# A change to a kernel

A Trainium2 kernel in raw Bass. Each change is traced through the code before it is run; then its result is given, and at the end why.

## The inputs

From the reference program:

~~~python
D_MODEL = 1024
BATCH = 1
SEQ = 256
DEPTH = 1
DEC_BATCH = 8
DEC_SEQ = 1
PAST_LEN = 1024
PAGE_SIZE = 128
R_HEADS = 4
R_DK = 128
R_DV = 256
R_CHUNK = 128
A_HEADS = 8
A_DH = 128
MOBA_BLOCK = 256
MOBA_TOPK = 3
Q_CHUNK = 64
ROPE_THETA = 10000.0
N_GROUPS = 4
EXPERTS_PER_GROUP = 8
N_EXPERTS = N_GROUPS * EXPERTS_PER_GROUP
D_EXPERT = 256
TOP_K_INNER = 2
EPS = 1e-6
R_QK_W = R_HEADS * R_DK
R_V_W = R_HEADS * R_DV
A_W = A_HEADS * A_DH
D_IN = 2 * R_QK_W + 2 * R_V_W + 3 * A_W + 2 * D_MODEL
kernel_name = 'retention_moba_hier_moe_step'
_drawn_inputs = setup_inputs
def setup_inputs(seed: int = 0) -> dict:
    key = jax.random.key(seed)
    ks = jax.random.split(key, 20)
    n_pages = PAST_LEN // PAGE_SIZE
    n_used = DEC_BATCH * n_pages
    n_pool = (n_used * 5 + 3) // 4
    perm = jax.random.permutation(ks[0], n_pool)
    page_table = perm[:n_used].reshape(DEC_BATCH, n_pages).astype(jnp.int32)
    f32 = jnp.float32
    nrm = lambda k, shape, s: jax.random.normal(k, shape, f32) * s
    return {
        'x_prompt': nrm(ks[1], (BATCH, SEQ, D_MODEL), 1.0),
        'x_sample': nrm(ks[2], (DEC_BATCH, DEC_SEQ, D_MODEL), 1.0),
        'cache_k': nrm(ks[3], (DEPTH, n_pool, PAGE_SIZE, A_HEADS, A_DH), 1.0),
        'cache_v': nrm(ks[4], (DEPTH, n_pool, PAGE_SIZE, A_HEADS, A_DH), 1.0),
        'state_ret': nrm(ks[5], (DEPTH, DEC_BATCH, R_HEADS, R_DK, R_DV), 0.1),
        'page_table': page_table,
        'norm_mix': 1.0 + nrm(ks[6], (DEPTH, D_MODEL), 0.02),
        'w_in': nrm(ks[7], (DEPTH, D_MODEL, D_IN), D_MODEL ** -0.5),
        'w_ret_o': nrm(ks[8], (DEPTH, R_V_W, D_MODEL), R_V_W ** -0.5),
        'w_att_o': nrm(ks[9], (DEPTH, A_W, D_MODEL), A_W ** -0.5),
        'w_o': nrm(ks[10], (DEPTH, D_MODEL, D_MODEL), D_MODEL ** -0.5),
        'norm_ffn': 1.0 + nrm(ks[11], (DEPTH, D_MODEL), 0.02),
        'w_router_group': nrm(ks[12], (DEPTH, D_MODEL, N_GROUPS), D_MODEL ** -0.5),
        'b_router_group': nrm(ks[13], (DEPTH, N_GROUPS), 0.01),
        'w_router_expert': nrm(ks[14], (DEPTH, D_MODEL, N_GROUPS, EXPERTS_PER_GROUP), D_MODEL ** -0.5),
        'b_router_expert': nrm(ks[15], (DEPTH, N_GROUPS, EXPERTS_PER_GROUP), 0.01),
        'w_gate': nrm(ks[16], (DEPTH, N_EXPERTS, D_MODEL, D_EXPERT), D_MODEL ** -0.5),
        'w_up': nrm(ks[17], (DEPTH, N_EXPERTS, D_MODEL, D_EXPERT), D_MODEL ** -0.5),
        'w_down': nrm(ks[18], (DEPTH, N_EXPERTS, D_EXPERT, D_MODEL), D_EXPERT ** -0.5),
        'norm_final': 1.0 + nrm(ks[19], (D_MODEL,), 0.02),
    }
def setup_inputs(seed=0):
    import zlib
    import numpy as np
    out = dict(_drawn_inputs(seed))
    spreads = {}
    factors = {'b_router_group': 8.0, 'b_router_expert': 5.99, 'norm_final': 2.826}
    for name, (base, spread) in spreads.items():
        noise = np.random.default_rng([zlib.crc32(name.encode()), seed]).standard_normal(out[name].shape)
        drawn = base * np.exp(spread * noise) if base else spread * noise
        out[name] = __import__('jax').numpy.asarray(drawn.astype(out[name].dtype))
    for name, factor in factors.items():
        out[name] = (out[name] * factor).astype(out[name].dtype)
    return out
~~~

## The kernel

This version passes the check below. Parts that the changes do not touch are left out, as marked.

~~~python
from contextlib import ExitStack
import numpy as np
import concourse.bass as bass
from concourse import mybir
from concourse.alu_op_type import AluOpType as ALU
ACT = mybir.ActivationFunctionType
AX = mybir.AxisListType
F32 = mybir.dt.float32
I32 = mybir.dt.int32
P = 128
DM = 1024
KT = DM // P
S = 256
NB = 8
T = S + NB
RH, RDV = 4, 256
AH, DH = 8, 128
# ... lines 18 to 20 left out
G, EPG = 4, 8
NE = G * EPG
DE = 256
FB = DE // P
CAP = 32
# ... lines 26 to 32 stand in the diff
BIG = 1.0e30
NOWHERE = 4096
SETS = 7
EPS = 1e-6
TOPK = 3
ROWS = (P, P, NB)
_WIDTHS = [("ident", P), ("ones", P), ("upper", P), ("causal", 3 * P), ("rmask", RH * P), ("rdec", RH * P),
           ("kdec", RH), ("rope", 2 * T), ("diag", NB * NB), ("own", AH), ("spread", NB * AH), ("edge", EDGES), ("slot", CAP),
           ("order", NE), ("val", 6), ("tile", XT), ("before", 16), ("after", 16)]
# ... lines 42 to 46 left out
def shape_constants():
# ... lines 48 to 71 left out
    put("tile", np.tile(np.arange(XT), (P, 1)))
# ... lines 73 to 75 left out
    put("before", np.tile((m < n).reshape(1, -1), (P, 1)))
    put("after", np.tile((m > n).reshape(1, -1), (P, 1)))
    put("spread", np.repeat(np.eye(NB), AH, 1), NB)
    return c
LD = [float(np.log(1.0 - 2.0 ** (-5.0 - h))) for h in range(RH)]
RING = 6
# ... lines 82 to 84 left out
N_O = DM // UC
# ... lines 86 to 97 left out
AT = {u: i for i, u in enumerate(UNITS)}
# ... lines 99 to 125 left out
def build(nc, x_prompt, x_sample, cache_k, cache_v, state_ret, page_table, norm_mix, w_in, w_ret_o, w_att_o,
# ... lines 127 to 129 left out
    with ctx:
# ... lines 131 to 134 left out
        def sem(name):
# ... lines 136 to 140 left out
        ring = [ring_all[:, i, :] for i in range(RING)]
# ... lines 142 to 144 left out
        gain = sb("gain", [P, DM])
# ... lines 146 to 149 left out
        xs = sb("xs", [P, 3, DM])
# ... lines 151 to 153 left out
        zdec_all = sb("zdec", [P, 4096])
# ... lines 155 to 172 left out
        st = sb("st", [P, 16])
# ... lines 174 to 217 left out
        down_of = lambda e: last_down if e == NE - 1 else down_w[e % SETS]
        xgT = [gain[:, 512 * i:512 * (i + 1)] for i in range(2)]
# ... lines 220 to 223 left out
        h2n = (gain, rows_a, rows_b)
        fbuf = [ring[i][:, 0:DM] for i in range(4)]
        fsam, fsq = ring[4][0:NB, 0:DM], ring[4][0:NB, DM:2 * DM]
        qrow, krow = zdec[:, 0:DM], zdec[:, DM:2 * DM]
# ... lines 228 to 230 left out
        texp_i = sb("texp_i", [1, XT + 1], I32)
# ... lines 232 to 248 left out
        onA, onB, xB = small(P, 6, CAP), small(P, 6, NE), small(P, 6, XT)
        xA = onA
        posE, wE, xBw, selx = small(P, 3, NE), small(P, 3, NE), small(P, 6, XT), prod
        dest, wrap, xbase = small(P, NT), small(P, NT), small(P, NE)
        xcnt, xtmp, xcnt_b = small(NE, 1), small(NE, 1), small(NE, P)
        xcum, xt2, xexp = small(1, NE), small(1, NE), small(1, XT + 1)
        assert r_at[0] <= 2048
        zps = [pb(f"zps{i}", [P, 512]) for i in range(2)]
        nps = [pb(f"nps{i}", [P, 512]) for i in range(2)]
        bps = pb("bps", [P, 1024])
        mps = pb("mps", [P, 1024])
        accs = [bps, mps]
# ... lines 261 to 264 left out
        (s_x, s_const, s_tab, s_router_in) = map(sem, ("x_in", "const_in", "page_table_in", "router_in"))
        s_ident, s_gT, s_wre, h_sq, h_rs, h_row = map(sem, ("ident_in", "gain_column_in", "router_expert_in", "h_square", "h_rsqrt", "h_root_row"))
        slot_in = [sem(f"slot_in{i}") for i in range(RING)]
        v_soon_in = [sem(f"v_soon_in{i}") for i in range(V_SOON)]
        k_in = [sem(f"k_in{i}") for i in range(KRING)]
        v_used, page_done, dve, acts = map(sem, ("v_used", "page_done", "dve_chain", "act_chain"))
        h_ready, hT_ps, hT_done = map(sem, ("h_ready", "hT_ps", "hT_done"))
        z_ready, zt_done, n_ready, n_done = map(sem, ("z_ready", "zt_done", "n_ready", "n_done"))
        z_free = [sem(f"z_free{i}") for i in range(2)]
        rope_done, pchain = map(sem, ("rope_done", "pool_chain"))
        q_out, v_out = map(sem, ("q_rows_out", "v_rows_out"))
        qb_in = [sem(f"qb_in{i}") for i in range(2)]
        vb_in = [[sem(f"vb_in{i}{c}") for c in range(2)] for i in range(2)]
        out_done = sem("out_done")
        a_S, a_P, a_PT, a_PTc, a_O, a_Oc, a_mx, a_ex = map(sem, (
            "a_S", "a_P", "a_PT", "a_PTc", "a_O", "a_Oc", "a_mx", "a_ex"))
        r_B, r_Bc, r_Bs, r_qd, r_C, r_fin, r_N, r_X, r_Xc, r_silu, r_st = map(sem, (
            "r_B", "r_Bc", "r_Bs", "r_qd", "r_C", "r_fin", "r_N", "r_X", "r_Xc", "r_silu", "r_st"))
        r_root = sem("r_root")
        d_S, d_O, d_mul, d_N, d_X, d_Xc, d_qm = map(sem, (
            "d_S", "d_O", "d_mul", "d_N", "d_X", "d_Xc", "d_qm"))
        st_in = [sem(f"st_in{i}") for i in range(3)]
        st_out = [sem(f"st_out{i}") for i in range(3)]
        f_S, f_mx, f_ex, f_P, f_PT, f_PTc, f_att, f_new, f_nT = map(sem, (
            "f_S", "f_mx", "f_ex", "f_P", "f_PT", "f_PTc", "f_att", "f_new", "f_nT"))
        m_done, h2_out, pw_zero, f_vo, f_own = map(sem, ("m_done", "h2_out", "pw_zero", "f_vo", "f_own"))
        x_T, x_Tc, y_T, wr_done, l_T, l_Tc, t_log, h2_root = map(sem, (
            "x_T", "x_T_copied", "y_T", "router_scaled", "logits_T", "logits_T_copied", "t_log", "h2_root"))
        y_sq, t_oh, t_pos, t_lhs, t_idx, t_e2 = map(sem, (
            "y_square", "t_oh", "t_pos", "t_lhs", "t_idx", "t_e2"))
        t_exp, t_tabs = map(sem, (
            "t_exp", "t_tabs"))
        x_in2 = [sem(f"xg_in{i}") for i in range(2)]
        e_T, e_Tc, e_GU, e_sg, e_ac, e_H, e_Hc, e_D, e_Dc = map(sem, (
            "e_T", "e_Tc", "e_GU", "e_sg", "e_ac", "e_H", "e_Hc", "e_D", "e_Dc"))
        e_pick, e_pickT, e_pickTc, e_S, e_Sc, e_C = map(sem, ("e_pick", "e_pickT", "e_pickTc", "e_S", "e_Sc", "e_C"))
        gu_in = [sem(f"gate_up_in{i}") for i in range(SETS)]
        d_in = [sem(f"down_in{i}") for i in range(SETS)]
# ... lines 303 to 309 stand in the diff
            for t in range(2):
                sp.dma_start(xs[:, t, :], x_prompt[0, P * t:P * (t + 1), :]).then_inc(s_x, 16)
            sp.dma_start(xs[0:NB, 2, :], x_sample.rearrange("b s d -> (b s) d")).then_inc(s_x, 16)
            sp.dma_start(ptab[:, :], page_table.rearrange("b n -> (b n)").rearrange("(o n) -> o n", o=1)).then_inc(s_tab, 16)
            def slot_free(n):
# ... lines 315 to 324 left out
            def col_unit(n, w, c, inner):
                src = w.rearrange("(p k) c -> p k c", k=KT) if inner else w.rearrange("(k p) c -> p k c", p=P)
                unit(n, ring[n % RING][:, :].rearrange("p (k c) -> p k c", k=KT), src[:, :, c:c + UC])
# ... lines 328 to 342 left out
            def value_pages(j, out, signal):
                for k in range(2):
                    pid = sp.value_load(ptab[0:1, 2 * j + k:2 * j + k + 1], min_val=0, max_val=NPOOL - 1)
                    sp.dma_start(out[:, DM * k:DM * (k + 1)],
                                 cache_v[0, bass.ds(pid, 1)].rearrange("o s h d -> (o s) (h d)")).then_inc(signal, 16)
            for n, (kind, j) in enumerate(UNITS):
# ... lines 349 to 352 left out
                elif kind == "v":
                    slot_free(n)
                    value_pages(j, ring[n % RING], slot_in[n % RING])
# ... lines 356 to 369 left out
            def gate_up_in(b, e):
                for a, w in enumerate((w_gate, w_up)):
# ... lines 372 to 404 left out
            def next_down(e):
                sp.wait_ge(e_D, 2 * ((e - SETS) // 4 + 1))
                down_in(e % SETS, e)
            downs = SETS
            for e in range(SETS, NE):
                sp.wait_ge(e_GU, e + 1 - SETS)
# ... lines 411 to 416 left out
            sp.wait_ge(e_D, 2 * ((NE - 2 - SETS) // 4 + 1))
            sp.wait_ge(residual_read, 1)
            for half, signals in enumerate((d_in, None)):
                for e in range(NE - 4, NE):
                    sp.dma_start(down_of(e).rearrange("p (f n) -> p f n", f=FB)[:, :, 512 * half:512 * (half + 1)],
                                 w_down[0, bass.ds(e, 1), :, 512 * half:512 * (half + 1)].rearrange("o (f p) n -> p (o f) n", p=P)
                                 ).then_inc(signals[e % SETS] if signals else d_last, 16)
            sp.wait_ge(t_exp, 1)
            extra = sp.value_load(texp_i[0:1, XT:XT + 1], min_val=0, max_val=XT)
            with sp.If(extra > 0):
                with sp.Fori(0, XT // 2) as j:
                    for a in range(2):
# ... lines 429 to 431 left out
                        sp.wait_ge(e_D, j * 4 + (2 * NQUAD + 2 * a))
                        down_in(a, ex)
                sp.wait_ge(e_GU, NE + XT)
            sp.wait_ge(e_GU, NE)
            sp.dma_start(gain[:, :], norm_final.rearrange("(o d) -> o d", o=1).partition_broadcast(P)
                         .rearrange("p o d -> p (o d)")).then_inc(fgain, 16)
            for n, t in enumerate((0, 1)):
                sp.wait_ge(o_x[t], 1)
                sp.dma_start(y_prompt[0, P * t:P * (t + 1), :], fbuf[2 + t]).then_inc(o_w, 16)
            sp.wait_ge(o_w, 48)
        @block.gpsimd
        def _(pool):
            link_n = [0]
            def link(ins):
                link_n[0] += 1
                ins.then_inc(pchain, 1)
                pool.wait_ge(pchain, link_n[0])
# ... lines 449 to 455 left out
            for lo, hi in ((0, 584), (648, DM)):
# ... lines 457 to 487 left out
            pool.dma_start(v_rows, dret[:, DM:2 * DM]).then_inc(v_out, 16)
# ... lines 489 to 510 left out
            for p in range(NPAIR):
# ... lines 512 to 515 left out
            pool.wait_ge(t_exp, 1)
            extra = pool.value_load(texp_i[0:1, XT:XT + 1], min_val=0, max_val=XT)
            pool.wait_ge(t_idx, 2)
            with pool.If(extra > 0):
                with pool.Fori(0, XT) as j:
                    pool.wait_ge(e_T, j + NPAIR)
                    pool.tensor_copy(tcol[:, 0:1], tidx_i[:, bass.ds(j + NE, 1)]).then_inc(pchain, 1)
                    pool.wait_ge(pchain, j + (base + 1))
                    pool.sem_inc(past_wait, 1)
                    gather(0, xg[0][0:CAP, :], tcol[0:CAP, 0:1])
# ... lines 526 to 535 stand in the diff
        @block.scalar
        def _(act):
            act.dma_start(gT[:, :], norm_mix.rearrange("o (p k) -> p (o k)", k=KT)).then_inc(s_gT, 16)
            act.dma_start(cst[:, 0:2 * P], consts[:, 0:2 * P]).then_inc(s_ident, 16)
            act.dma_start(cst[:, 2 * P:CW], consts[:, 2 * P:CW]).then_inc(s_const, 16)
            def load_x():
                for t in range(2):
                    act.dma_start(xs[:, t, :], x_prompt[0, P * t:P * (t + 1), :]).then_inc(s_x, 16)
                act.dma_start(xs[0:NB, 2, :], x_sample.rearrange("b s d -> (b s) d")).then_inc(s_x, 16)
            chain = [0]
            def link(ins):
                chain[0] += 1
                ins.then_inc(acts, 1)
                act.wait_ge(acts, chain[0])
# ... lines 550 to 552 left out
            act.activation(qb[0][:, :], xs[:, 1, :], ACT.Square, accum_out=st[:, 13:14]).then_inc(h_sq, 1)
            act.wait_ge(s_gT, 16)
            for k in range(KT):
                act.wait_ge(hT_ps, k + 1)
                act.activation(hT[:, k, :], (zps + nps)[k % 4][:, 0:T], ACT.Copy, scale=gT[:, k:k + 1]).then_inc(hT_done, 1)
# ... lines 558 to 562 left out
            def rows_of(j, q):
                act.wait_ge(n_ready, j + 1)
                ps = nps[j % 2][:, 0:384].rearrange("p (t d) -> p t d", t=3)
# ... lines 566 to 568 left out
                elif q < 24:
                    copy(zatt[:, :, c:c + P], ps[:, 0:2, :]).then_inc(n_done, 1)
                    copy(zdec[0:NB, c:c + P], ps[0:NB, 2, :]).then_inc(n_done, 1)
                elif q < 32:
                    a, r = COL["kdec"][0], q - 28
                    for t in range(2):
                        act.activation(kdd[:, t, r, :], ps[:, t, :], ACT.Copy, scale=cst[:, a + r:a + r + 1]).then_inc(n_done, 1)
# ... lines 576 to 581 left out
            def own_copy(m):
# ... lines 583 to 587 left out
                z, ps = zt[m % 2], zps[m % 2]
                if m in ROTATED:
                    scale = DH ** -0.5 if m < 8 or 24 <= m < 28 else 1.0
                    act.activation(z[:, :], ps[:, 0:T], ACT.Copy, scale=scale)
                    act.activation(zs[m % 2][0:64, :], ps[64:128, 0:T], ACT.Copy, scale=scale)
                    act.activation(zs[m % 2][64:128, :], ps[0:64, 0:T], ACT.Copy, scale=scale).then_inc(zt_done, 1)
# ... lines 594 to 597 left out
            def next_weights(n):
                src = w_in[0].rearrange("(p k) c -> p k c", k=KT)[:, :, in_column(n):in_column(n) + UC]
                act.dma_start(ring[n % RING][:, :].rearrange("p (k c) -> p k c", k=KT), src).then_inc(slot_in[n % RING], 16)
            def attention(s):
# ... lines 602 to 608 left out
                if k == 1:
                    if h < AH:
                        act.wait_ge(a_mx, h + 1)
                        for t, (lo, hi) in enumerate(((0, 128), (128, 384))):
                            act.activation(sm[:, lo:hi], sm[:, lo:hi], ACT.Exp, bias=st[:, t:t + 1],
                                           accum_out=st[:, 2 + t:3 + t]).then_inc(a_ex, 1)
# ... lines 615 to 617 left out
            def retention(m):
                for r in range(RH):
# ... lines 620 to 626 left out
                    if k == 5:
                        act.wait_ge(r_root, r + 1)
                        for t in range(2):
                            act.activation(zret[:, t, 2048 + RDV * r:2048 + RDV * (r + 1)], lo[:, 256 * t:256 * (t + 1)],
                                           ACT.Identity, bias=gst[:, r % 2, 22 + t:23 + t],
                                           scale=gst[:, r % 2, 18 + t:19 + t]).then_inc(r_N, 1)
                        act.wait_ge(r_fin, r + 1)
                        act.dma_start(ret_prompt[0, 0, r], sfin[r]).then_inc(r_st, 16)
            for m in range(2 * N_IN):
# ... lines 636 to 642 left out
                elif m < 48:
                    copy(retT[:, m - 40, :], zps[m % 2][:, 0:T]).then_inc(zt_done, 1)
                else:
                    act.activation(sigT[:, m - 48, :], zps[m % 2][:, 0:T], ACT.Sigmoid).then_inc(z_free[m % 2], 1)
# ... lines 647 to 654 left out
                if m + 1 in SAMPLE_AT:
                    b = SAMPLE_AT.index(m + 1)
                    act.wait_ge(st_in[b % 3], 16 * (b // 3 + 1))
                    for h in range(RH):
                        act.activation(stt[b % 3][:, h, :], stt[b % 3][:, h, :], ACT.Copy,
                                       scale=float(np.exp(LD[h]))).then_inc(d_mul, 1)
            act.wait_ge(f_mx, 1)
            act.activation(sc64, sc64, ACT.Exp, bias=sm64[:, 2:3], accum_out=sm64[:, 3:4]).then_inc(f_ex, 1)
# ... lines 663 to 671 left out
            for k in range(KT):
                act.wait_ge(x_T, k + 1)
                copy(xT[:, k, :], zps[k % 2][:, 0:T]).then_inc(x_Tc, 1)
            act.wait_ge(r_st, 16 * RH)
            act.wait_ge(v_used, N_V)
            copy(vo, nps[0][:, :]).then_inc(f_vo, 1)
            for k in range(8):
# ... lines 679 to 683 left out
                copy(zt[m % 2][:, :], zps[m % 2][:, 0:T]).then_inc(zt_done, 1)
                if k == 6:
                    act.wait_ge(n_done, 2 * (N_ROWS + 6))
                    for t in (0, 2):
                        act.activation(h2n[t][0:ROWS[t], 0:768], xs[0:ROWS[t], t, 0:768], ACT.Square,
                                       accum_out=st[0:ROWS[t], 6 + t:7 + t]).then_inc(y_sq, 1)
# ... lines 690 to 692 left out
            for t, r in enumerate(ROWS):
                link(act.activation(h2n[t][0:r, :], xs[0:r, t, :], ACT.Copy, scale=st[0:r, 9 + t:10 + t]))
# ... lines 695 to 697 left out
            def silu(par, n):
                act.wait_ge(e_GU, n)
                act.activation(hid[par], nps[par][:, 0:64], ACT.Silu).then_inc(e_sg, 1)
            def h_copy(par, q, i, n, used):
# ... lines 702 to 704 left out
                copy(acT[q % 2][:, 64 * i:64 * (i + 1)], nps[par][:, 256:256 + FB * CAP]).then_inc(e_Hc, 1)
            def y_copy(bank, rows, half, n):
                act.wait_ge(e_D, n)
                copy(ysb[rows, 512 * half:512 * (half + 1)], bank[rows, :]).then_inc(e_Dc, 1)
            def pick_copy(q, rows, n):
                act.wait_ge(e_pickT, n)
# ... lines 711 to 723 stand in the diff
                with act.Fori(0, XT) as j:
                    silu(0, j + (NE + 1))
                    h_copy(0, 0, 0, j + (NE + 1), None)
                    pick_copy(0, CAP, j + (NQUAD + 1))
                    for half in range(2):
                        y_copy(zps[1], slice(0, CAP), half, j * 2 + (2 * NQUAD + half + 1))
# ... lines 730 to 745 stand in the diff
        @block.tensor
        def _(pe):
            pe.wait_ge(s_ident, 16)
            def tr(out, in_, rows):
                return pe.transpose(out, in_, ident[0:rows, 0:rows])
            def all_tiles(ps, src, k):
                for t, r in enumerate(ROWS):
                    mm = tr(ps[:, P * t:P * t + r], src[0:r, t, k:DM:KT], r)
                return mm
            pe.wait_ge(s_x, 48)
            for k in range(KT):
                if k >= 4:
                    pe.wait_ge(hT_done, k - 3)
                all_tiles((zps + nps)[k % 4], xs, k).then_inc(hT_ps, 1)
            pe.wait_ge(h_rs, 1)
            for t, r in enumerate(ROWS):
                mm = pe.matmul(bps[:, P * t:P * t + r], st[0:r, 9 + t:10 + t].to_broadcast([r, P]), ident[0:r, 0:r],
# ... lines 763 to 766 left out
            def features(n, fb, m, rhs):
                if fb == 0:
                    pe.wait_ge(slot_in[n % RING], slot_value(n))
                w = ring[n % RING][:, :].rearrange("p (k c) -> p k c", k=KT)
                for k in range(KT):
                    if m == 0:
                        pe.wait_ge(h_ready, k + 1)
                    mm = pe.matmul(zps[m % 2][:, 0:T], w[:, k, P * fb:P * (fb + 1)], rhs[:, k, :],
                                   start=(k == 0), stop=(k == KT - 1))
                mm.then_inc(z_ready, 1)
            def rows_out(j):
                if j >= 2:
                    pe.wait_ge(n_done, 2 * (j - 1))
                return [nps[j % 2][:, P * t:P * (t + 1)] for t in range(3)]
# ... lines 781 to 796 left out
            def last_rows(k):
                pe.wait_ge(zt_done, 48 + k + 1)
                out = rows_out(N_ROWS + k)
                for t, r in enumerate(ROWS):
# ... lines 801 to 1007 left out
            def tile_rows():
                pe.wait_ge(t_lhs, 4)
                row_table(bps[:, 768:768 + XT], xA, xB)
            def x_tr(par, x_value, copied, picked, rows):
                if copied is not None:
                    pe.wait_ge(e_Tc, copied)
# ... lines 1014 to 1017 left out
                for k in range(KT):
                    at = slice(2 * CAP * par, 2 * CAP * par + rows)
                    mm = pe.transpose(zps[0][:, 2 * CAP * k:2 * CAP * k + rows], xg[par][0:rows, k:DM:KT], ident[at, at])
                mm.then_inc(e_T, 1)
            def gate_up(par, x, b, x_copied, landed):
                pe.wait_ge(e_Tc, x_copied)
                pe.wait_ge(gu_in[b], landed)
                w = gate_up_w[b].rearrange("p a (k f) -> p a k f", k=KT)
                for k in range(KT):
                    for q in range(TILES):
                        f = P * (q % 2) + 64 * (q // 2)
                        mm = pe.matmul(nps[par][CAP * q:CAP * (q + 1), 0:P].rearrange("p (a f) -> p a f", a=2),
# ... lines 1030 to 1032 left out
            def h_tr(par, n):
                pe.wait_ge(e_ac, n)
                pe.sem_inc(past_wait, 1)
                for h in range(2):
                    at = slice(64 * h, 64 * (h + 1))
                    mm = pe.matmul(nps[par][at, 256:256 + 64], hid[par][at, :], ident[at, at], start=True, stop=True,
                                   tile_position=(64 * h, 64 * h))
                mm.then_inc(e_H, 1)
            def down(bank, q, experts, half, h_copied):
                pe.wait_ge(e_Hc, h_copied)
                for b, landed, _ in experts:
                    pe.wait_ge(d_in[b], landed)
                pe.sem_inc(past_wait, 1)
                for f in range(FB):
                    for i, (_, _, w) in enumerate(experts):
                        mm = pe.matmul(bank[CAP * i:CAP * (i + 1), 0:512], acT[q % 2][:, 64 * i + CAP * f:64 * i + CAP * (f + 1)],
                                       w.rearrange("p (f n) -> p f n", f=FB)[:, f, 512 * half:512 * (half + 1)],
                                       start=(f == 0), stop=(f == FB - 1), tile_position=(0, CAP * i), skip_group_check=True)
                mm.then_inc(e_D, 1)
            def pick_turn(q, rows, n, x_copied):
                pe.wait_ge(e_pick, n)
                pe.wait_ge(e_Tc, x_copied)
                pe.sem_inc(past_wait, 1)
                for t, r in enumerate(ROWS):
                    mm = tr(zps[0][0:rows, P * t:P * t + r], pick[q % 2][0:r, t, 0:rows], r)
                mm.then_inc(e_pickT, 1)
            def add_rows(t, q, half, rows):
                return pe.matmul(accs[t][:, 512 * half:512 * (half + 1)], pickT[q % 2][0:rows, P * t:P * (t + 1)],
                                 ysb[0:rows, 512 * half:512 * (half + 1)], start=False, stop=True, skip_group_check=True)
            def sample_rows(bank, q, half, rows):
                pe.matmul(bank[0:NB, :], pickT[q % 2][0:rows, S:T], ysb[0:rows, 512 * half:512 * (half + 1)],
                          start=True, stop=True).then_inc(e_S, 1)
            y_n, s_n = [0], [0]
            def quad_half(q, half):
                pe.wait_ge(e_pickTc, q + 1)
                pe.wait_ge(e_Dc, 2 * q + half + 1)
                for t in range(2):
                    add_rows(t, q, half, P)
                pe.wait_ge(e_Dc, y_n[0])
                if s_n[0]:
                    pe.wait_ge(e_Sc, s_n[0])
                sample_rows(zps[1], q, half, P)
                s_n[0] += 1
            def residual_in():
                pe.wait_ge(t_idx, 2)
                for t in range(2):
                    for half in range(2):
                        mm = pe.matmul(accs[t][:, 512 * half:512 * (half + 1)], ident, xs[:, t, 512 * half:512 * (half + 1)],
                                  start=True, stop=True, skip_group_check=True)
                mm.then_inc(residual_read, 1)
            def pair_x(p):
                x_tr(p % 2, 16 * (p // 2 + 1), p if p >= 1 else None, (p - 1) // 2 if p >= 3 else None, 2 * CAP)
            def expert_gate_up(e):
# ... lines 1086 to 1098 stand in the diff
            pair_x(0)
            for e in range(NE):
# ... lines 1101 to 1109 stand in the diff
                    if at == e:
                        quad_half(q, half)
                if e == 2:
                    tile_base()
                if e == 4:
                    tile_rows()
                if e == 7:
                    residual_in()
            q = NQUAD - 1
            quad_down(q, 0)
# ... lines 1120 to 1127 stand in the diff
            add_rows(0, q, 1, P).then_inc(e_C, 1)
            add_rows(1, q, 1, P).then_inc(e_C, 1)
            pe.wait_ge(t_exp, 1)
            extra = pe.value_load(texp_i[0:1, XT:XT + 1], min_val=0, max_val=XT)
            with pe.If(extra > 0):
                with pe.Fori(0, XT // 2) as j:
                    for a in range(2):
                        x_tr(0, j * 32 + 16 * (a + NPAIR // 2 + 1), j * 2 + (a + NPAIR), j * 2 + (a + NQUAD), CAP)
                        gate_up(0, xgT[0], a, j * 2 + (a + NPAIR + 1), j * 32 + 32 * (-(-NE // SETS) + 1))
                        h_tr(0, j * 2 + (a + NE + 1))
                        pick_turn(0, CAP, j * 2 + (a + NQUAD + 1), j * 2 + (a + NPAIR + 1))
                        pe.wait_ge(e_Sc, j * 4 + (2 * a + 2 * NQUAD))
                        for half in range(2):
                            if half:
                                pe.wait_ge(e_Dc, j * 4 + (2 * a + 2 * NQUAD + 1))
                            down(zps[1], 0, [(a, j * 16 + 16 * (-(-NE // SETS) + 1), down_w[a])], half, j * 2 + (a + NE + 1))
                        pe.wait_ge(e_pickTc, j * 2 + (a + NQUAD + 1))
                        pe.wait_ge(e_Dc, j * 4 + (2 * a + 2 * NQUAD + 2))
                        pe.sem_inc(past_wait, 1)
                        for half in range(2):
                            for t in range(2):
                                mm = add_rows(t, 0, half, CAP)
                            if half:
                                mm.then_inc(e_C, 1)
                            sample_rows((zps, nps)[half][1], 0, half, CAP)
        @block.vector
        def _(v):
            chain = [0]
            def link(ins):
                chain[0] += 1
                ins.then_inc(dve, 1)
                v.wait_ge(dve, chain[0])
# ... lines 1160 to 1171 left out
            link(v.memset(st[:, 14:15], 1.0))
            v.wait_ge(s_x, 48)
            link(v.tensor_tensor_reduce(junkx[:, :], xs[:, 0, :], xs[:, 0, :], 1.0, 0.0, ALU.mult, ALU.add, st[:, 12:13]))
            link(v.tensor_tensor_reduce(junkx[0:NB, :], xs[0:NB, 2, :], xs[0:NB, 2, :], 1.0, 0.0, ALU.mult, ALU.add,
                                        st[0:NB, 14:15]))
            v.wait_ge(h_sq, 1)
            hx, hy, ht = st[:, 12:15], st[:, 9:12], st[:, 6:9]
            link(v.tensor_scalar(hx, hx, 1.0 / DM, EPS, ALU.mult, ALU.add))
# ... lines 1180 to 1197 left out
            def a_max(h):
# ... lines 1199 to 1202 left out
                v.tensor_reduce(st[:, 0:1], sm[:, 0:128], AX.X, ALU.max, negate=True)
                link(v.tensor_reduce(st[:, 1:2], sm[:, 128:384], AX.X, ALU.max, negate=True))
                v.sem_inc(a_mx, 1)
            def a_scale(h):
                v.wait_ge(a_ex, 2 * (h + 1))
                link(v.reciprocal(st[:, 4:6], st[:, 2:4]))
                v.tensor_scalar(sm[:, 0:128], sm[:, 0:128], st[:, 4:5], None, ALU.mult)
                link(v.tensor_scalar(sm[:, 128:384], sm[:, 128:384], st[:, 5:6], None, ALU.mult))
# ... lines 1211 to 1319 left out
            v.tensor_tensor(w1, w1, cc("before", 64), ALU.mult)
            link(v.tensor_tensor(w2, w2, cc("after", 64), ALU.mult))
# ... lines 1322 to 1343 left out
            for k in range(8):
                m = 64 + k
                v.wait_ge(z_ready, m + 1)
                v.tensor_tensor(mT[:, k, :], zps[m % 2][:, 0:T], sigT[:, k, :], ALU.mult).then_inc(z_free[m % 2], 1)
# ... lines 1348 to 1354 left out
            for k in range(8):
                m = 72 + k
                v.wait_ge(z_ready, m + 1)
                v.tensor_tensor(mtmp[k % 2], zps[m % 2][:, 0:T], sigT[:, 8 + k, :], ALU.mult).then_inc(z_free[m % 2], 1)
# ... lines 1359 to 1432 left out
            d, w = rows_from(bps[0:2 * CAP, 768:768 + NE], slice(0, 2 * CAP), 0, NE)
            link(v.tensor_scalar(w, d, T - 0.5, -float(T), ALU.is_gt, ALU.mult))
            for i in range(2):
                at = slice(CAP * i, CAP * (i + 1))
                ins = v.tensor_tensor(tidx_i[at, 0:NPAIR], w[at, i:NE:2], d[at, i:NE:2], ALU.add)
            link(ins)
            v.sem_inc(t_idx, 1)
            d, w = rows_from(bps[:, 768:768 + NE], slice(0, P), 0, NE)
# ... lines 1441 to 1461 left out
            def tile_tables():
                v.wait_ge(t_pos, 3)
                link(v.tensor_copy(xbase, mps[:, 640:640 + NE]))
                link(v.tensor_copy(xexp[:, XT:XT + 1], mps[0:1, 704:705]))
# ... lines 1466 to 1474 left out
                link(v.tensor_tensor(xB, cc("tile").unsqueeze(1).to_broadcast([P, 6, XT]),
                                     tile6.unsqueeze(2).to_broadcast([P, 6, XT]), ALU.is_equal))
                for k in range(2):
                    ins = v.tensor_tensor(xBw[:, 3 * k:3 * k + 3, :], xB[:, 3 * k:3 * k + 3, :],
                                          wk[:, k, :].unsqueeze(2).to_broadcast([P, 3, XT]), ALU.mult)
                link(ins)
                link(v.tensor_tensor(xB, xB, cc("val").unsqueeze(2).to_broadcast([P, 6, XT]), ALU.mult))
                link(v.tensor_tensor(xA, cc("slot").unsqueeze(1).to_broadcast([P, 6, CAP]),
                                     slot6.unsqueeze(2).to_broadcast([P, 6, CAP]), ALU.is_equal))
# ... lines 1484 to 1489 stand in the diff
                link(v.tensor_copy(texp_i[:, :], xexp))
                v.sem_inc(t_exp, 1)
            def tile_rows():
                v.wait_ge(t_tabs, 2)
                d, w = rows_from(bps[:, 768:768 + XT], slice(0, P), NE, NT)
# ... lines 1495 to 1497 left out
            def x_copy(par, n, rows):
                v.wait_ge(e_T, n)
                v.tensor_tensor(xgT[par].rearrange("p (k s) -> p k s", k=KT)[:, :, 0:rows],
                                zps[0][:, :].rearrange("p (k s) -> p k s", k=KT)[:, :, 0:rows],
                                fT[:, :].unsqueeze(2).to_broadcast([P, KT, rows]), ALU.mult).then_inc(e_Tc, 1)
            def hidden(par, n):
                v.wait_ge(e_sg, n)
                v.tensor_tensor(hid[par], hid[par], nps[par][:, 64:128], ALU.mult).then_inc(e_ac, 1)
            def pick_rows(q):
# ... lines 1507 to 1511 left out
                of = slice(4 * q, 4 * (q + 1))
                link(v.tensor_tensor(out, slots, posE[:, :, of].unsqueeze(3).to_broadcast(shape), ALU.is_equal))
                v.tensor_tensor(out, out, wE[:, :, of].unsqueeze(3).to_broadcast(shape), ALU.mult).then_inc(e_pick, 1)
            def sample_add(bank, half, n):
                v.wait_ge(e_S, n)
                at = xs[0:NB, 2, 512 * half:512 * (half + 1)]
                v.tensor_tensor(at, at, bank[0:NB, :], ALU.add).then_inc(e_Sc, 1)
            x_copy(0, 1, 2 * CAP)
            for e in range(NE):
                hidden(e % 2, e + 1)
                if e % 2 == 0 and e // 2 + 1 < NPAIR:
                    x_copy((e // 2 + 1) % 2, e // 2 + 2, 2 * CAP)
                if e == 0:
                    token_weights()
                if e % 4 == 1:
                    pick_rows(e // 4)
                if e == 1:
                    tile_counts()
# ... lines 1530 to 1542 stand in the diff
                with v.Fori(0, XT) as j:
                    x_copy(0, j + (NPAIR + 1), CAP)
                    hidden(0, j + (NE + 1))
                    v.wait_ge(e_pickT, j + NQUAD)
                    v.sem_inc(past_wait, 1)
                    shape = [P, 6, CAP]
                    v.tensor_tensor(selx, xA, xBw[:, :, bass.ds(j, 1)].to_broadcast(shape), ALU.mult).then_inc(e_selx, 1)
                    v.wait_ge(e_selx, j + 1)
                    v.sem_inc(past_wait, 1)
                    v.tensor_tensor(pick[0][:, :, 0:CAP], selx[:, 0:3, :], selx[:, 3:6, :], ALU.add).then_inc(e_pick, 1)
                    for half in range(2):
                        sample_add((zps, nps)[half][1], half, j * 2 + (2 * NQUAD + half + 1))
# ... lines 1555 to 1572 stand in the diff
_OUT = [(1, S, DM), (NB, 1, DM), (1, 1, S, AH, DH), (1, 1, S, AH, DH), (1, 1, RH, P, RDV), (1, NB, 1, AH, DH),
        (1, NB, 1, AH, DH), (1, NB, RH, P, RDV)]
def kernel(**inputs):
    import concourse.bacc as bacc
    from concourse.bass_utils import run_bass_kernel_spmd
# ... lines 1578 to 1585 left out
    for i, shape in enumerate(_OUT):
# ... lines 1587 to 1590 left out
~~~

## The check

Each version is built for the chip and then run in the instruction-level simulator with its race detector on. The run must end, and the outputs must be finite and agree with the reference within bounds. A version can fail by a data race, a semaphore race, a deadlock, NaN or inf, wrong values, a read of memory that it has not written, or a refusal by the build. The simulator fills memory that was never written with NaN and refuses most reads of bytes that still belong to an earlier tile. The race detector takes semaphore waits and drains, with what follows from them, as order. Queue order serves between TensorE's matmuls and transposes, except in the row-tile case below; on another engine it does not order a compute instruction's write after an earlier compute instruction's read, whatever the distance. It also counts as data races, when nothing orders them, two engines on one PSUM bank and 32-partition quadrant, reads included; two matmuls from different row tiles of one tiling mode into one bank and quadrant; and two Pool instructions in which different Q7 cores both read or both write the same 16 partitions, the cores being counted from each operand's start partition. A wait on an engine's compute instruction covers its earlier compute instructions. Most reads of SBUF or PSUM bytes last written under another tensor's name are refused, padding included.

## Change 1, to the kernel above

~~~diff
--- before.py
+++ after.py
@@ -26,7 +26,7 @@
 TILES = P // CAP
 NPAIR = NE // 2
 NQUAD = NE // 4
-ADD_AT = {(q, half): 4 * q + 6 + half + 2 * (q == 0) for q in range(NQUAD - 1) for half in range(2)}
+ADD_AT = {(q, half): 4 * q + 6 + half + 2 * (q == 0) for q in range(NQUAD - 2) for half in range(2)}
 EDGES = (T - 1) // CAP
 XT = (2 * T) // (CAP + 1)
 NT = NE + XT
@@ -303,7 +303,7 @@
         o_w, d_last, past_wait = map(sem, ("o_w", "down_last", "past_wait"))
         o_x = [sem(f"o_x{t}") for t in range(3)]
         f_sq, f_gained, f_root, e_selx = map(sem, ("final_square", "final_gained", "final_root", "e_selx"))
-        fgain, residual_read = map(sem, ("fgain", "residual_read"))
+        fgain, residual_read, half_sum, f_again = map(sem, ("fgain", "residual_read", "half_sum", "final_square_again"))
         block = ctx.enter_context(nc.Block())
         @block.sync
         def _(sp):
@@ -526,10 +526,10 @@
                 pool.wait_ge(e_Sc, 2 * NQUAD + 2 * XT)
             pool.wait_ge(e_Sc, 2 * NQUAD)
             pool.wait_ge(fgain, 16)
-            pool.tensor_tensor(fbuf[1][0:NB, :], xs[0:NB, 2, :], gain[0:NB, :], ALU.mult).then_inc(f_gained, 1)
+            pool.tensor_tensor(fbuf[1][0:NB, 0:512], xs[0:NB, 2, 0:512], gain[0:NB, 0:512], ALU.mult).then_inc(f_gained, 1)
             pool.wait_ge(f_root, 1)
             pool.wait_ge(f_gained, 1)
-            pool.tensor_scalar(fsam, fbuf[1][0:NB, :], st[0:NB, 11:12], None, ALU.mult).then_inc(o_x[2], 1)
+            pool.tensor_scalar(fsam[:, 0:512], fbuf[1][0:NB, 0:512], st[0:NB, 11:12], None, ALU.mult).then_inc(o_x[2], 1)
             pool.wait_ge(out_done, 16 * 6)
             for i in range(3):
                 pool.wait_ge(st_out[i], 16 * len(range(i, NB, 3)))
@@ -711,13 +711,23 @@
                 copy(pickT[q % 2][0:rows, :], zps[0][0:rows, 0:T]).then_inc(e_pickTc, 1)
             for e in range(NE):
                 silu(e % 2, e + 1)
-                if e >= 5 and e % 4 in (1, 2):
+                if 5 <= e < NE - 3 and e % 4 in (1, 2):
                     y_copy(zps[1], slice(0, P), e % 4 - 1, 2 * (e // 4 - 1) + e % 4)
+                if e == NE - 3:
+                    y_copy(zps[1], slice(0, P), 0, 2 * NQUAD - 3)
+                    y_copy(zps[0], slice(0, P), 1, 2 * NQUAD - 2)
                 h_copy(e % 2, e // 4, e % 4, e + 1, 2 * (e // 4 - 1) if e >= 8 else None)
                 if e % 4 == 2:
                     pick_copy(e // 4, P, e // 4 + 1)
-            for half, bank in enumerate((zps[1], nps[0])):
-                y_copy(bank, slice(0, P), half, 2 * NQUAD - 1 + half)
+            def square(t, half):
+                at = slice(512 * half, 512 * (half + 1))
+                return act.activation((fbuf[0], ring[5][:, 0:DM])[t][:, at], accs[t][:, at], ACT.Square, scale=1.0 / 32,
+                                      accum_out=st[:, 6 + t + 6 * half:7 + t + 6 * half])
+            y_copy(zps[1], slice(0, P), 0, 2 * NQUAD - 1)
+            for t in range(2):
+                act.wait_ge(half_sum, t + 1)
+                square(t, 0).then_inc(f_sq, 1)
+            y_copy(nps[0], slice(0, P), 1, 2 * NQUAD)
             act.wait_ge(t_exp, 1)
             extra = act.value_load(texp_i[0:1, XT:XT + 1], min_val=0, max_val=XT)
             with act.If(extra > 0):
@@ -730,16 +740,14 @@
                     act.wait_ge(e_C, j + 3)
                     act.wait_ge(e_Sc, j * 2 + (2 * NQUAD + 2))
                     act.sem_inc(past_wait, 1)
-            act.wait_ge(t_exp, 1)
-            def square(t):
+                for t in range(2):
+                    square(t, 0).then_inc(f_again, 1)
+            for t in range(2):
                 act.wait_ge(e_C, t + 1)
-                act.activation((fbuf[0], ring[5][:, 0:DM])[t], accs[t][:, :], ACT.Square,
-                               accum_out=st[:, 12 + t:13 + t]).then_inc(f_sq, 1)
-            square(0)
-            square(1)
+                square(t, 1).then_inc(f_sq, 1)
             act.wait_ge(f_root, 1)
             act.activation(fbuf[2], xs[:, 0, :], ACT.Copy, scale=st[:, 9:10]).then_inc(o_x[0], 1)
-            act.wait_ge(o_x[2], 1)
+            act.wait_ge(o_x[2], 2)
             act.dma_start(y_sample.rearrange("b s d -> (b s) d"), fsam).then_inc(o_w, 16)
             act.wait_ge(o_w, 48)
             act.wait_ge(r_st, 16 * RH)
@@ -1086,13 +1094,16 @@
                 gate_up(e % 2, xgT[e // 2 % 2][:, CAP * (e % 2):], e % SETS, e // 2 + 1, 32 * (e // SETS + 1))
             def quad_down(q, half):
                 last = q == NQUAD - 1 and half == 1
+                turned_bank = q == NQUAD - 2 and half == 1
                 if last:
                     pe.wait_ge(d_last, 64)
-                if y_n[0] and not last:
+                if turned_bank:
+                    pe.wait_ge(e_Tc, NPAIR)
+                elif y_n[0] and not last:
                     pe.wait_ge(e_Dc, y_n[0])
-                if s_n[0]:
+                if s_n[0] and not turned_bank:
                     pe.wait_ge(e_Sc, s_n[0])
-                down(nps[0] if last else zps[1], q, [(e % SETS, 16 * (e // SETS + 1), down_of(e)) for e in range(4 * q, 4 * q + 4)],
+                down(nps[0] if last else zps[0] if turned_bank else zps[1], q, [(e % SETS, 16 * (e // SETS + 1), down_of(e)) for e in range(4 * q, 4 * q + 4)],
                      half, 4 * q + 4)
                 y_n[0] += 1
             pe.wait_ge(t_idx, 1)
@@ -1101,9 +1112,15 @@
                 expert_gate_up(e)
                 if e % 2 == 0 and e // 2 + 1 < NPAIR:
                     pair_x(e // 2 + 1)
-                if e >= 5 and e % 4 in (1, 2):
+                if 5 <= e < NE - 3 and e % 4 in (1, 2):
                     quad_down(e // 4 - 1, e % 4 - 1)
+                if e == NE - 3:
+                    quad_down(NQUAD - 2, 0)
+                    quad_down(NQUAD - 2, 1)
                 h_tr(e % 2, e + 1)
+                if e == NE - 3:
+                    quad_half(NQUAD - 2, 0)
+                    quad_half(NQUAD - 2, 1)
                 if e % 4 == 2:
                     pick_turn(e // 4, P, e // 4 + 1, min(e // 2 + 2, NPAIR))
                 for (q, half), at in ADD_AT.items():
@@ -1120,8 +1137,8 @@
             pe.wait_ge(e_pickTc, NQUAD)
             pe.wait_ge(e_Dc, 2 * NQUAD - 1)
             sample_rows(zps[1], q, 0, P)
-            add_rows(0, q, 0, P)
-            add_rows(1, q, 0, P)
+            add_rows(0, q, 0, P).then_inc(half_sum, 1)
+            add_rows(1, q, 0, P).then_inc(half_sum, 1)
             quad_down(q, 1)
             pe.wait_ge(e_Dc, 2 * NQUAD)
             sample_rows(nps[1], q, 1, P)
@@ -1484,6 +1501,7 @@
                 v.sem_inc(t_lhs, 1)
             def tile_experts():
                 link(v.memset(st[:, 14:15], 1.0))
+                link(v.memset(st[:, 8:9], 1.0))
                 for j in range(XT):
                     link(v.tensor_scalar(xt2[:, 0:NE - 1], xbase[0:1, 1:NE], j + 0.5, None, ALU.is_lt))
                     link(v.tensor_reduce(xexp[:, j:j + 1], xt2[:, 0:NE - 1], AX.X, ALU.add))
@@ -1530,13 +1548,22 @@
                 for (q, half), at in ADD_AT.items():
                     if at == e:
                         sample_add(zps[1], half, 2 * q + half + 1)
+                if e == NE - 3:
+                    sample_add(zps[1], 0, 2 * NQUAD - 3)
+                    sample_add(zps[1], 1, 2 * NQUAD - 2)
                 if e == 3:
                     tile_tables()
                 if e == 5:
                     tile_rows()
                 if e == 9:
                     tile_experts()
+            def sample_square(half, n):
+                v.wait_ge(e_Sc, n)
+                at = slice(512 * half, 512 * (half + 1))
+                link(v.tensor_tensor_reduce(fsq[:, at], xs[0:NB, 2, at], xs[0:NB, 2, at], 1.0 / DM, 0.0, ALU.mult, ALU.add,
+                                            st[0:NB, 8 + 6 * half:9 + 6 * half]))
             sample_add(zps[1], 0, 2 * NQUAD - 1)
+            sample_square(0, 2 * NQUAD - 1)
             sample_add(nps[1], 1, 2 * NQUAD)
             extra = v.value_load(texp_i[0:1, XT:XT + 1], min_val=0, max_val=XT)
             with v.If(extra > 0):
@@ -1555,18 +1582,23 @@
                     v.wait_ge(e_C, j + 3)
                     v.wait_ge(e_Sc, j * 2 + (2 * NQUAD + 2))
                     v.sem_inc(past_wait, 1)
-            v.wait_ge(e_Sc, 2 * NQUAD)
+                sample_square(0, 2 * NQUAD + 2 * XT)
+                v.wait_ge(f_again, 2)
             v.wait_ge(fgain, 16)
-            link(v.tensor_tensor_reduce(fsq, xs[0:NB, 2, :], xs[0:NB, 2, :], 1.0, 0.0, ALU.mult, ALU.add, st[0:NB, 14:15]))
-            v.wait_ge(f_sq, 1)
-            link(v.tensor_tensor(xs[:, 0, :], accs[0][:, :], gain[:, :], ALU.mult))
-            v.wait_ge(f_sq, 2)
-            fx, fr, ft = st[:, 12:15], st[:, 9:12], st[:, 6:9]
-            link(v.tensor_scalar(fx, fx, 1.0 / DM, EPS, ALU.mult, ALU.add))
+            for half in range(2):
+                v.wait_ge(f_sq, 1 + 2 * half)
+                v.tensor_tensor(xs[:, 0, 512 * half:512 * (half + 1)], accs[0][:, 512 * half:512 * (half + 1)],
+                                gain[:, 512 * half:512 * (half + 1)], ALU.mult)
+            sample_square(1, 2 * NQUAD)
+            v.wait_ge(f_sq, 4)
+            fx, fr, ft = st[:, 12:15], st[:, 9:12], st[:, 3:6]
+            link(v.scalar_tensor_tensor(out=fx, in0=fx, scalar=EPS, in1=st[:, 6:9], op0=ALU.add, op1=ALU.add))
             roots(fr, fx, ft)
             v.sem_inc(f_root, 1)
             v.scalar_tensor_tensor(out=fbuf[3], in0=accs[1][:, :], scalar=st[:, 10:11], in1=gain[:, :],
                                    op0=ALU.mult, op1=ALU.mult).then_inc(o_x[1], 1)
+            v.scalar_tensor_tensor(out=fsam[:, 512:1024], in0=xs[0:NB, 2, 512:1024], scalar=st[0:NB, 11:12],
+                                   in1=gain[0:NB, 512:1024], op0=ALU.mult, op1=ALU.mult).then_inc(o_x[2], 1)
 _IN = ["x_prompt", "x_sample", "cache_k", "cache_v", "state_ret", "page_table", "norm_mix", "w_in", "w_ret_o", "w_att_o",
        "w_o", "norm_ffn", "w_router_group", "b_router_group", "w_router_expert", "b_router_expert", "w_gate", "w_up",
        "w_down", "norm_final"]
~~~

### Trace

1. The hunks in order.
- `ADD_AT` covers q 0..5.
- New semaphores `half_sum` and `f_again`.
- Pool multiplies and scales only sample columns 0:512.
- ACT: `y_copy` of quad 6 moves to e = 29, half 1 from `zps[1]` to `zps[0]`. The squares split by half into `st` 6, 7, 12, 13, and those of half 0 are repeated inside `act.If`. The wait becomes `o_x[2]` ≥ 2.
- PE: both halves of quad 6 at e = 29, half 1 into `zps[0]`; `half_sum` increments.
- Vector: a memset of `st[:,8:9]`, sample adds of quad 6 at e = 29, `sample_square` called three times (once inside `v.If`), a new final sum, scratch `st[:,3:6]`, and a write of `fsam[:,512:1024]`.

2. `ADD_AT`. q = 0 gives 8, 9; q = 1 gives 10, 11; q = 5 gives 26, 27. Quad 6, formerly at 30 and 31, is now explicit at e = 29. On PE `s_n` is 12 on reaching e = 29 and `y_n` is 12, which agrees with the `e_Sc` and `e_Dc` counts.

3. Is `zps[0]` free for `quad_down(6, 1)`? Its last writer is `pair_x(15)` at e = 28, which waited `e_pickTc` ≥ (15-1)//2 = 7, so pick 6 had been copied. Its reader is `x_copy(1, 16)`, and `pe.wait_ge(e_Tc, NPAIR)` is 16. The next writer is `pick_turn(7)` at e = 30, after `quad_half(6, 1)` waited `e_Dc` ≥ 14, the `y_copy` of `zps[0]`. Both sides are ordered.

4. Can e = 29 block? PE runs gate_up 29, then down 13 with `e_Dc` ≥ 12, `e_Sc` ≥ 12 and `e_Hc` ≥ 28, then down 14. ACT does silu 29, then copies 13 and 14, then waits `e_H` for 30. Vector does hidden 29, which lets `h_tr` run. `quad_half(6, 0)` issues sample product 13; `quad_half(6, 1)` waits `e_Sc` ≥ 13, supplied by the explicit `sample_add` at e = 29. No cycle appears. `ysb` is free, since quad 5 was added at 26 and 27, before down 13, and matmuls complete in program order.

5. Tail on PE. `quad_down(7, 0)` waits `e_Dc` ≥ 14 and `e_Sc` ≥ 14. Then come sample product 15 and `add_rows` of half 0 with `half_sum` 1 and 2. ACT reads bank 0 of `bps` and then of `mps`, while PE proceeds to `nps[0]`, `nps[1]` and the second banks of `bps` and `mps`. These are different banks. In the extra loop the first add waits `e_pickTc` 9, which ACT increments after its squares, so those reads are covered.

6. Early writes over weights. ACT writes columns 0:512 of `ring[0]` and `ring[5]`; vector writes `ring[4][0:NB, 1024:1536]`. Half 1 of a down weight view reads 512:1024 and 1536:2048, so views laid on whole ring slots would not overlap these writes. The placement of `down_w`, `gate_up_w` and `last_down` is left out, so no fault is claimed here. `xs[:, 0, ...]` is written after `sample_add(nps[1], 1, 16)`, whose `e_S` 16 follows the last down.

7. Values. ACT computes (x/32)^2 = x^2/1024, the mean contribution. Vector scales by 1/DM. The sum is `fx + EPS + st[:,6:9]`. Column 8 is 1.0 on rows outside the sample, column 14 likewise, so the roots are finite. `f_sq` order is (0,0), (1,0), (0,1), (1,1); waits 1, 3 and 4 match their banks.

8. `o_x[2]` receives one increment from Pool and one from vector, and ACT waits for the total 2, so neither can stand in for the other. The two halves of `fsam` are disjoint. Pool needs `f_root` and `f_gained` first, both given. Vector operands are SBUF, or one PSUM input per instruction.

9. Vector chain. `link` does `chain[0] += 1`, `ins.then_inc(dve, 1)`, `v.wait_ge(dve, chain[0])`, and the number is a Python constant fixed while building. `sample_square` ends in `link(...)`. Does every call execute? The calls are: one before the `If`; `sample_square(0, 2 * NQUAD + 2 * XT)` indented under `with v.If(extra > 0):` and outside the `Fori`; and `sample_square(1, 2 * NQUAD)` after it. Let the first leave chain at C and dve at C.

10. With extra > 0: the inner call raises both to C + 1, and the next waits C + 2 and gets it. `f_again` reaches 2 from ACT. The old squares' slots are rewritten after `e_C` waits that depend on ACT's `e_pickTc`. This path closes.

11. With extra = 0: the branch is skipped, so dve stays at C while `chain[0]` is C + 1 from the build. `sample_square(1, 16)` increments dve to C + 1 and waits for C + 2. Is there another increment of `dve`? The hunk has no else branch and no compensating `sem_inc`, and later increments stand behind this wait on the same engine. The loop body uses `e_selx`, `e_pick` and `past_wait` rather than `link`, so the old branch left the chain alone. Vector stops there. `f_root` never comes; ACT, Pool and SP wait for it or for `o_x`.

12. Which path do the inputs take? 264 tokens times 2 choices is 528 assignments over 32 experts, a mean of 16.5 against CAP = 32. With a spread near 4 and biases of about 0.08 and 0.06, exceeding 32 in any expert is unlikely. So extra = 0 is the expected path, though the routing itself is not computed here.

13. Weighing. The quad 6 move and the bank use close by step 3's waits. The unseen overlays of step 6 remain only a possibility. The unmatched chain count of step 11 is certain on every schedule whenever no expert overflows. The forecast is a hang on the vector queue at the link of the second-half sample square.

Verdict before the run: it deadlocks (chance of passing: 8 in 100).

### Result

The version deadlocked.

~~~text
DeadlockException: Deadlock detected!
simulate(): machine quiescent with 6 timeline(s) still parked — deadlock:
  Core 0: DVE waits for an instruction of its own.
  The program has branches, so an instruction said to be still to come may never run.
  Core 0: DVE is stuck at I-8758 (EventSemaphore, just before kernel.py:1595): dve_chain (Sem126) is 272 and must be >= 273. DVE I-8759 (TensorScalarPtr, kernel.py:1595) would add 1, but comes 1 instruction after this wait, on the same engine; 11 more instructions would add to it.
  Core 0: PL is stuck at I-2552 (EventSemaphore, just before kernel.py:532): final_root (Sem250) is 0 and must be >= 1. DVE I-8783 (EventSemaphore, just before kernel.py:1598) would add 1, but comes 13 instructions after I-8758, where DVE is stuck.
  Core 0: ACT is stuck at I-3416 (Activation, kernel.py:749): final_root (Sem250) is 0 and must be >= 1. DVE I-8783 (EventSemaphore, just before kernel.py:1598) would add 1, but comes 13 instructions after I-8758, where DVE is stuck.
  Core 0: PE is stuck at I-8795 (EventSemaphore): barrier_Pool_Activation_PE_DVE_SP_release (Sem97) is 0 and must be >= 1. PL I-8802 (EventSemaphore) would add 4, but comes 7 instructions after I-2552, where PL is stuck.
  Core 0: SP is stuck at I-2232 (DMACopy, kernel.py:440): o_x0 (Sem245) is 0 and must be >= 1. ACT I-3416 (Activation, kernel.py:749) would add 1, but ACT is stuck at it.
~~~

## Trying a fix

Step 11 found this fault. DVE I-8758 is the wait of `sample_square(1, 2 * NQUAD)`: dve_chain is 272, C + 1, where 273, C + 2, is asked. PL and ACT lack final_root; SP lacks o_x0. The branch can take completion order outside the build-time chain, which `e_selx` supplies.

~~~diff
--- before.py
+++ after.py
@@ -1561,8 +1561,8 @@
                 v.wait_ge(e_Sc, n)
                 at = slice(512 * half, 512 * (half + 1))
-                link(v.tensor_tensor_reduce(fsq[:, at], xs[0:NB, 2, at], xs[0:NB, 2, at], 1.0 / DM, 0.0, ALU.mult, ALU.add,
-                                            st[0:NB, 8 + 6 * half:9 + 6 * half]))
+                return v.tensor_tensor_reduce(fsq[:, at], xs[0:NB, 2, at], xs[0:NB, 2, at], 1.0 / DM, 0.0, ALU.mult, ALU.add,
+                                              st[0:NB, 8 + 6 * half:9 + 6 * half])
             sample_add(zps[1], 0, 2 * NQUAD - 1)
-            sample_square(0, 2 * NQUAD - 1)
+            link(sample_square(0, 2 * NQUAD - 1))
             sample_add(nps[1], 1, 2 * NQUAD)
             extra = v.value_load(texp_i[0:1, XT:XT + 1], min_val=0, max_val=XT)
@@ -1583,5 +1583,6 @@
                     v.wait_ge(e_Sc, j * 2 + (2 * NQUAD + 2))
                     v.sem_inc(past_wait, 1)
-                sample_square(0, 2 * NQUAD + 2 * XT)
+                sample_square(0, 2 * NQUAD + 2 * XT).then_inc(e_selx, 1)
+                v.wait_ge(e_selx, XT + 1)
                 v.wait_ge(f_again, 2)
             v.wait_ge(fgain, 16)
@@ -1590,5 +1591,5 @@
                 v.tensor_tensor(xs[:, 0, 512 * half:512 * (half + 1)], accs[0][:, 512 * half:512 * (half + 1)],
                                 gain[:, 512 * half:512 * (half + 1)], ALU.mult)
-            sample_square(1, 2 * NQUAD)
+            link(sample_square(1, 2 * NQUAD))
             v.wait_ge(f_sq, 4)
             fx, fr, ft = st[:, 12:15], st[:, 9:12], st[:, 3:6]
~~~

The two links outside the branch now match their increments whether or not the branch runs. Inside it, the loop gives `e_selx` 16 and the repeated square makes 17, which is `XT + 1`. The patch adds no memory and no new semaphore. The remaining risk is the early square scratch over weights in left-out overlays, or a numerical slip in the final root that the hang hid. Neither is visible in the printed lines, so passing is more likely than not. Chance of passing: 77 in 100.

The patched version passed the check.

The run confirms that the chain closes on the path taken, where `extra` is 0; the patched version was not run on a chip. The taken branch, with its `e_selx` wait, did not run. The patch cures the fault and keeps the whole change. It gives up no overlap on the skipped path. No other `link` is printed under `with v.If(extra > 0):`.

## Why change 1 failed

A count that is fixed while the program is built and waited for after a run-time branch must not exceed the increments made at run time, on either side of the branch. The rule follows from the code of `link` and from the message. Before the change the branch waited on other semaphores, and each printed `link` on vector stood outside it, so the counts could not part. A chip would hang too: the Trainium skill's page on debugging hangs names unsatisfiable semaphore waits as a cause.

The trace in hindsight. The forecast was right. Step 11 decided it and holds.

Step 12 rested on an estimate of the routing; the printed counts fit a skipped branch, which settles it. Step 6 left open whether the early scratch writes in the `ring` slots overlie weights, because the placement lines are left out. The patched version keeps those writes and passed, so they bring no fault that the check sees on the skipped path. Step 10, on the taken branch, is not run.

To carry over. When a helper that counts a semaphore at build time is called inside a run-time branch, compare the build count with the run count on the skipped path at the first wait after the branch.
